# A change to a kernel

A Trainium2 kernel in Tile for eight cores. Each change is traced through the code before it is run; then its result is given, and at the end why.

## The inputs

From the reference program:

~~~python
D_MODEL = 1024
BATCH = 1
SEQ = 256
DEPTH = 2
N_A_LAYERS = DEPTH // 2
N_B_LAYERS = DEPTH - N_A_LAYERS
D_FF = 4 * D_MODEL
NORM_EPS = 1e-6
RWKV_HEAD = 64
RWKV_HEADS = D_MODEL // RWKV_HEAD
D_DECAY_LORA = 64
D_AAA_LORA = 64
D_GATE_LORA = 160
GN_EPS = 64e-5
NSA_HEADS = 16
NSA_GROUPS = 4
NSA_HPG = NSA_HEADS // NSA_GROUPS
HEAD_DIM = 64
CMP_LEN = 32
CMP_STRIDE = 16
CMP_RATIO = CMP_LEN // CMP_STRIDE
SLC_LEN = 64
SLC_RATIO = SLC_LEN // CMP_STRIDE
TOP_N = 16
WINDOW = 512
PHI_HIDDEN = 128
Q_BLOCK = 64
N_KV_SLOTS = 6
FORCED_SCORE = 1e4
NEG_INF = -1e30
kernel_name = 'hybrid_rwkv7_nsa_yoco'
~~~

## The kernel

This version passes the check below. Parts that the changes do not touch are left out, as marked.

~~~python
import math
from contextlib import ExitStack
import numpy as np
import ml_dtypes
import concourse.bass as bass
import concourse.tile as tile
from concourse import mybir
AF = mybir.ActivationFunctionType
ALU = mybir.AluOpType
AX = mybir.AxisListType
BF = mybir.dt.bfloat16
F32 = mybir.dt.float32
ET = mybir.EngineType
G8 = [list(range(8))]
ALL = ("core_a", "core_b", "hbm")
EPS = 1e-6
# ... lines 17 to 19 left out
def input_shard_spec():
    col = (None, None, ALL)
    vec = (None, ALL)
    return {
# ... lines 24 to 32 left out
        "rw_wb": col, "rw_ab": col, "rw_gb": col,
        "rw_rk": (None, ALL, None),
    }
def _constants():
# ... lines 37 to 40 left out
    blk = (s[:, None] // 8) == (s[None, :] // 8)
    parts = {}
    parts["ident"] = np.eye(128)
    parts["ones"] = np.full((128, 128), 1.0 / 1024)
    parts["blk"] = same * 1.0
# ... lines 46 to 48 left out
    parts["mdT"] = (same & lt & blk) * 1.0
    parts["mst"] = (same & lt) * 1.0
    parts["mof"] = (same & lt.T & ~blk) * 1.0
# ... lines 52 to 58 left out
    for k, v in parts.items():
        names[k] = (off, v.shape[1])
        off += v.shape[1]
        cols.append(v)
    return np.concatenate(cols, 1).astype(ml_dtypes.bfloat16), names
def bc(ap, axis, n):
    a = ap.unsqueeze(axis)
    shp = list(a.shape)
    shp[axis] = n
    return a.to_broadcast(shp)
def kernel(tc, ins, outs, dbg=None):
    nc = tc.nc
    V, S, P, T, SP = nc.vector, nc.scalar, nc.gpsimd, nc.tensor, nc.sync
    out = outs[0]
    def dump(name, ap):
# ... lines 74 to 80 stand in the diff
        def phase(name):
            stk.close()
            cur[0] = stk.enter_context(tc.sbuf_pool(name=name, bufs=1, reuse_waits="tile"))
        def st(shape, dt=BF, name=None, keep=False, tag=None, bufs=1):
            cnt[0] += 1
            kw = {"tag": tag, "bufs": bufs} if tag else {}
            return (sb if keep else cur[0]).tile(list(shape), dt, name=name or f"t{cnt[0]}", **kw)
        def ps(shape, dt=F32):
# ... lines 89 to 169 stand in the diff
        def rsq(o, i, e):
            S.activation(out=o, in_=i, func=AF.Ln, bias=e)
            S.activation(out=o, in_=o, func=AF.Exp, scale=-0.5)
        def rstd_of(src, eps=EPS):
            sq = st([128, 8, 32])
            S.activation(out=sq[:], in_=src, func=AF.Square)
            p = ps([128, 32])
            for j in range(8):
                T.matmul(p[:], K("ones"), sq[:, j, :], start=j == 0, stop=j == 7)
# ... lines 179 to 303 stand in the diff
        P.tensor_scalar(sK[:], ta[:], vh[:, 3:4], omk[:], ALU.mult, ALU.add)
        k2 = st([128, 4, 64], F32)
        V.tensor_tensor(k2[:].rearrange("p c t -> p (c t)"), kps[:], sK[:], ALU.mult)
        qq = st([128, 4, 64], F32)
        V.scalar_tensor_tensor(qq[:].rearrange("p c t -> p (c t)"), ta[:], 1.0,
                               E2[:].rearrange("p c t -> p (c t)"), ALU.add, ALU.mult)
# ... lines 310 to 313 left out
        for t_ in (bd, kd, kkd, vbd):
            P.memset(t_[:], 0.0)
# ... lines 316 to 322 left out
            V.scalar_tensor_tensor(half(bd, h), hp(kkn, h), -0.5, hp(qq, h), ALU.mult, ALU.mult)
        for h in range(2):
# ... lines 325 to 342 stand in the diff
        for c_ in range(4):
            T.matmul(pNT[:, c_, :], bd[:, c_, :], kkd[:, c_, :], start=True, stop=True)
# ... lines 345 to 348 left out
        ptk = ps([128, 4, 128], BF)
        for c_ in range(4):
            T.transpose(ptk[:, c_, :], kkd[:, c_, :], ident)
        ptv = ps([128, 4, 128], BF)
        for c_ in range(4):
            T.transpose(ptv[:, c_, :], vbd[:, c_, :], ident)
        def mask4(name):
            return bc(K(name), 1, 4)
# ... lines 357 to 362 left out
        for h in range(2):
            S.copy(out=hp(Vst, h), in_=half(ptv, h))
        for h in range(2):
            S.copy(out=F0[h * 64:(h + 1) * 64, :, 64:128], in_=half(ptk, h))
        VB = st([128, 4, 128], name="VB")
        S.copy(out=VB[:], in_=ptv[:])
        pNd = ps([128, 4, 128], BF)
        for c_ in range(4):
            T.transpose(pNd[:, c_, :], NTd[:, c_, :], ident)
        S.copy(out=Nd[:], in_=pNd[:])
# ... lines 373 to 377 left out
        def mm4(lhsT, rhs, add=None, dt=F32, n=128):
            p = ps([128, 4, n])
            for c_ in range(4):
                if add is not None:
                    T.matmul(p[:, c_, :], ident, add[:, c_, :], start=True, stop=False)
                T.matmul(p[:, c_, :], lhsT[:, c_, :], rhs[:, c_, :], start=add is None, stop=True)
            return p
        def ev2(p, n=128):
            o = st([128, 4, n], tag="ev", bufs=8)
            V.tensor_copy(o[:, 0:2, :], p[:, 0:2, :])
            S.copy(out=o[:, 2:4, :], in_=p[:, 2:4, :])
# ... lines 389 to 391 left out
        EN = ev2(mm4(NTd, Nof, Nof))
        F1 = ev2(mm4(NTd, F0, F0))
# ... lines 394 to 405 stand in the diff
        EE4T = ev2(mm4(EE2, EE2T))
        F5 = ev2(mm4(EE2T, F4, F4))
        ptb, ptd = ps([128, 4, 128], BF), ps([128, 4, 128], BF)
        for c_ in range(3):
            T.transpose(ptb[:, c_, :], bd[:, c_, :], ident)
            T.transpose(ptd[:, c_, :], kd[:, c_, :], ident)
        bdt, kdt = st([128, 3, 128], name="bdt"), st([128, 3, 128], name="kdt")
        S.copy(out=bdt[:], in_=ptb[:, 0:3, :])
        S.copy(out=kdt[:], in_=ptd[:, 0:3, :])
        pR = ps([128, 2, 4, 64])
        for i, src in enumerate((bd, kd)):
            for c_ in range(4):
                T.matmul(pR[:, i, c_, :], src[:, c_, :], rd[:, c_, :], start=True, stop=True)
        RT = st([128, 2, 4, 64], name="RT")
        V.tensor_tensor(RT[:].rearrange("p a c t -> p (a c) t"), pR[:].rearrange("p a c t -> p (a c) t"),
                        bc(K("minc"), 1, 8), ALU.mult)
# ... lines 422 to 425 left out
        P.memset(UB[:], 0.0)
        P.memset(XB[:], 0.0)
        for h in range(2):
            (V.tensor_copy, S.copy)[h](out=half(XB, h), in_=F6[h * 64:(h + 1) * 64, :, 64:128])
        V.tensor_copy(U0[:], F6[:, :, 0:64])
        for h in range(2):
            P.tensor_copy(half(UB, h), hp(U0, h))
        pT = ps([128, 2, 128])
        for i, c_ in enumerate((1, 2)):
            T.matmul(pT[:, i, :], ident, ident, start=True, stop=False)
            T.matmul(pT[:, i, :], XB[:, c_, :], bdt[:, c_, :], start=False, stop=True)
        TT = st([128, 2, 128], name="TT")
        S.copy(out=TT[:], in_=pT[:])
# ... lines 439 to 443 left out
        for c_ in range(3):
            T.matmul(pP[:, c_, :], ident, rd[:, c_ + 1, :], start=True, stop=False)
# ... lines 446 to 452 left out
        S.copy(out=PT[:], in_=pP[:])
        SB = st([128, 3, 128], name="SB")
        P.memset(SB[:], 0.0)
        for i in range(2):
            p = ps([128, 64])
            T.matmul(p[:], TT[:, i, :], Sst[i][:], start=True, stop=True)
            V.scalar_tensor_tensor(Sst[i + 1][:], p[:], E1[:, i + 1, 64:65], Hs[:, i, :], ALU.mult, ALU.add)
        for i in range(3):
            for h in range(2):
                P.tensor_copy(SB[h * 64:(h + 1) * 64, i, h * 64:(h + 1) * 64], hp(Sst[i], h))
        pg = ps([128, 256])
        T.matmul(pg[:], gb0[:], sg1[:], start=True, stop=False)
        T.matmul(pg[:], gb1[:], sg2[:], start=False, stop=True)
        pbo = ps([128, 256])
        T.matmul(pbo[:], K("blk"), rkk[:], start=True, stop=True)
        Pg = st([128, 256], F32)
        S.activation(out=Pg[:], in_=pg[:], func=AF.Copy, scale=vf[:, 4:5])
        Qg = st([128, 256], F32)
        V.tensor_tensor(Qg[:], pbo[:], vsb[:], ALU.mult)
        V.scalar_tensor_tensor(Qg[:], Qg[:], vf[:, 5:6], pg[:], ALU.add, ALU.mult)
# ... lines 473 to 479 left out
        S.copy(out=yb[:], in_=pY[:].rearrange("p c t -> p (c t)"))
        dump("y", yb[:])
        pc = ps([128, 256])
        T.matmul(pc[:], K("cen"), yb[:], start=True, stop=True)
        ysq = st([128, 256])
        S.activation(out=ysq[:], in_=pc[:], func=AF.Square)
        pv = ps([128, 256])
        T.matmul(pv[:], K("blk64"), ysq[:], start=True, stop=True)
        gr = st([128, 256], F32)
        rsq(gr[:], pv[:], epsc[:, 1:2])
        V.tensor_tensor(gr[:], gr[:], Pg[:], ALU.mult)
        V.tensor_tensor(gr[:], pc[:], gr[:], ALU.mult)
# ... lines 492 to 537 stand in the diff
            P.tensor_tensor(t_[:], mod[:, m, :], ng[:, g_, :], ALU.mult)
            gg[nm] = t_
        sca = {}
        for nm, m, g_ in (("m0", 2, ng[:, 2, :]), ("q", 5, ng[:, 4, :]), ("m1", 8, ng[:, 6, :]), ("kv", 11, kvg[:])):
            t_ = st([128, 8], F32)
            V.scalar_tensor_tensor(t_[:], mod[:, m, :], 1.0, g_, ALU.add, ALU.mult)
            sca[nm] = t_
        shb = {}
        for nm, m in (("m0", 1), ("q", 4), ("m1", 7), ("kv", 10)):
            t_ = st([128, 8])
            P.tensor_copy(t_[:], mod[:, m, :])
            shb[nm] = t_
        def fold_up(l, key):
            up = ups[l]
            pb = ps([128, 4])
            uv = up[:].rearrange("k j (p m) -> k j m p", m=4)
            for m in range(4):
                for j in range(8):
# ... lines 556 to 566 stand in the diff
        pb = ps([128, 5])
        brow = ps([1, 134])
        kv5 = kvw[:].rearrange("p j (s n) -> p j s n", s=6)
        for i, s_ in enumerate((0, 1, 2, 4)):
            for hf in range(2):
                for j in range(8):
                    T.matmul(pb[hf * 64:(hf + 1) * 64, i:i + 1], kv5[:, j, s_, :], shb["kv"][:, j:j + 1],
                             start=j == 0, stop=j == 7)
        for j in range(8):
            T.matmul(pb[:, 4:5], qw[:, j, 0:128], shb["q"][:, j:j + 1], start=j == 0, stop=j == 7)
        for (o, w_, sh_) in ((0, kv5[:, :, 3, :], "kv"), (64, kv5[:, :, 5, :], "kv"), (128, qw[:, :, 128:134], "q")):
# ... lines 578 to 582 left out
        bq8 = st([128, 1], F32)
        V.tensor_scalar(bq8[:], bkv[:, 4:5], 0.125, None, ALU.mult)
# ... lines 585 to 594 stand in the diff
            e.tensor_scalar(kvf[:, j, 256:512].rearrange("p (a b n) -> p a b n", a=2, b=2), src, a_kv, None, ALU.mult)
            e.tensor_scalar(vtf[:, j, 0:128].rearrange("p (a n) -> p a n", a=2), kv5[:, j, 3:6:2, :], a_kv, None, ALU.mult)
# ... lines 597 to 665 stand in the diff
                T.matmul(p[:], w[:, j, col:col + 128], xa[:, :, j, :], start=j == 0, stop=j == 7)
            return p[:].rearrange("p r t -> p (r t)")
        kc2 = st([128, 2, 256], name="kc2")
        for i in range(2):
            p = fproj(kvf, i * 128)
            S.activation(out=kc2[0:64, i, :], in_=p[0:64, :], func=AF.Identity, bias=bkv[0:64, i:i + 1])
            V.tensor_scalar(kc2[64:128, i, 0:255], p[64:128, 1:256], bkv[64:128, i:i + 1], None, ALU.add)
        qT = st([128, 256], name="qT")
        p = fproj(qf, 0)
        S.activation(out=qT[:], in_=p, func=AF.Identity, bias=bq8[:], scale=0.125)
        ksw = st([128, 2, 256], name="ksw")
        for i in range(2):
            p = fproj(kvf, 256 + i * 128)
            V.tensor_scalar(ksw[:, i, :], p, bkv[:, 2 + i:3 + i], None, ALU.add)
        xc = st([128, 8, 256], name="xc")
        for j in range(8):
            (V if j % 2 else P).tensor_copy(xc[:, j, :].rearrange("p (r t) -> p r t", t=32), xa[:, :, j, :])
        ones1 = st([1, 128], F32)
        P.memset(ones1[:], 1.0)
        vtok = st([128, 2, 128], name="vtok")
        gat = st([128, 2, 6], F32, "gat")
        for b in range(2):
            p = ps([128, 134])
            T.matmul(p[:], ones1[:], browb[:], start=True, stop=False)
# ... lines 690 to 697 stand in the diff
                T.matmul(pz[:, i, :], cw1[:, i, l, :], kc2[:, i, 2 * l:2 * l + 225:16], start=l == 0, stop=l == 15)
# ... lines 699 to 709 stand in the diff
        T.matmul(pk[:], cw2[:, 0:2, :].rearrange("p a n -> p (a n)"), gz[:, 0, :], start=True, stop=True)
        pvc = ps([15, 64])
        T.matmul(pvc[:], gz[:, 1, :], cw2[:, 2, :], start=True, stop=True)
# ... lines 713 to 715 left out
        S.copy(out=vcm[:], in_=pvc[:])
        pS = [[ps([128, 512]) for _ in range(2)] for _ in range(2)]
        for h in range(2):
            for br in range(2):
                p = pS[h][br]
                T.matmul(p[:, 0:128], ident, K("caus"), start=True, stop=False)
                T.matmul(p[:, 0:128], hp(qT, h)[:, 0:128], hp(ksw, h)[:, br, 0:128], start=False, stop=True)
                T.matmul(p[:, 128:256], hp(qT, h)[:, 128:256], hp(ksw, h)[:, br, 0:128], start=True, stop=True)
                T.matmul(p[:, 256:384], ident, K("caus"), start=True, stop=False)
# ... lines 725 to 728 left out
        for h in range(2):
            for br in range(2):
                for qb in range(2):
                    sl = slice(0, 128) if qb == 0 else slice(128, 384)
                    V.tensor_reduce(mx[:, h, br, qb:qb + 1], pS[h][br][:, sl], AX.X, ALU.max, negate=True)
                    S.activation(out=Pm[:, h, br, sl], in_=pS[h][br][:, sl], func=AF.Exp,
                                 bias=mx[:, h, br, qb:qb + 1], accum_out=sm[:, h, br, qb:qb + 1])
        V.tensor_scalar(sm[:], sm[:], 1e-30, None, ALU.max)
        V.reciprocal(sm[:], sm[:])
        gv = gat[:].rearrange("p b (h g) -> p h g b", g=3)
# ... lines 739 to 744 left out
        pC = [ps([128, 2, 15]) for _ in range(2)]
# ... lines 746 to 752 left out
        V.tensor_reduce(cmx[:], cs_[:], AX.X, ALU.max)
        V.tensor_tensor(cs_[:], cs_[:], bc(cmx[:], 3, 15), ALU.subtract)
        S.activation(out=cs_[:], in_=cs_[:], func=AF.Exp)
        cmk = bc(K("cm")[:, 0:30].rearrange("p (b n) -> p b n", b=2), 1, 2)
        V.tensor_tensor(cs_[:], cs_[:], cmk, ALU.mult)
        csm = st([128, 2, 2], F32)
        V.tensor_reduce(csm[:], cs_[:], AX.X, ALU.add)
        V.tensor_scalar(csm[:], csm[:], 1e-30, None, ALU.max)
        V.reciprocal(csm[:], csm[:])
        V.tensor_tensor(csm[:], csm[:], gv[:, :, 0, :], ALU.mult)
        Pc = st([128, 2, 2, 15])
        V.tensor_tensor(Pc[:], cs_[:], bc(csm[:], 3, 15), ALU.mult)
        PTt = st([128, 2, 2, 384], name="PTt")
        for h in range(2):
            for br in range(2):
                p = ps([128, 384], BF)
                for i in range(3):
                    T.transpose(p[:, i * 128:(i + 1) * 128], Pm[:, h, br, i * 128:(i + 1) * 128], ident)
                (V.tensor_copy, S.copy)[br](out=PTt[:, h, br, :], in_=p[:])
        pcT = ps([15, 2, 2, 128], BF)
        for h in range(2):
            for qb in range(2):
                T.transpose(pcT[:, h, qb, :], Pc[:, h, qb, :], ident)
# ... lines 776 to 789 left out
        oT1 = st([128, 256], name="oT1")
        V.tensor_copy(oT1[:], pO[:])
# ... lines 792 to 800 stand in the diff
        V.tensor_copy(xb[:], x4[:])
        pf = ps([32, 8, 128], BF)
        for j in range(8):
            T.transpose(pf[:, j, :], xb[:, j, :], ident)
# ... lines 805 to 807 left out
        S.copy(out=fv[:, 4:8, :], in_=pf[:, 4:8, :])
        fA = st([32, 8, 1024], name="fA")
        gather(fA[:], fin[:])
        SP.dma_start(out=out[0].rearrange("(r t) n -> t r n", t=32), in_=fA[:])
        stk.close()
~~~

## The check

Each version is built for the chip and then run in the instruction-level simulator with its race detector on. The run must end, and the outputs must be finite and agree with the reference within bounds. A version can fail by a data race, a semaphore race, a deadlock, NaN or inf, wrong values, a read of memory that it has not written, or a refusal by the build. The simulator fills memory that was never written with NaN and refuses most reads of bytes that still belong to an earlier tile. Tile gives a tile its slot at its first write; tiles of one tag take their slots in the order in which the code first writes them, while other ready work may be reordered; a deadlock over slots is found when the kernel is built.

## Change 1, to the kernel above

~~~diff
--- before.py
+++ after.py
@@ -74,7 +74,7 @@
         if dbg is not None and name in dbg:
             SP.dma_start(out=dbg[name][tuple(slice(None) for _ in ap.shape)], in_=ap)
     with tc.sbuf_pool(name="sb", bufs=1) as sb, tc.psum_pool(name="pp", bufs=1) as pp, \
-            tc.manual_schedule(engines={ET.PE, ET.SP}):
+            tc.manual_schedule(engines={ET.PE, ET.SP, ET.Activation}):
         cnt = [0]
         cur = [sb]
         stk = ExitStack()
@@ -89,81 +89,120 @@
             cnt[0] += 1
             return pp.tile(list(shape), dt, name=f"p{cnt[0]}", tag="ps", bufs=8)
         def load(t_ap, src):
-            SP.dma_start(out=t_ap, in_=src)
+            return SP.dma_start(out=t_ap, in_=src)
+        def gate(later, earlier):
+            tc.add_manual_dep(later.ins, earlier.ins.name,
+                              mybir.DependencyInfo(mybir.DependencyClass.Sync, mybir.DependencyReason.DATA),
+                              reason="load window")
         def gather(dst, src, pat="R p f -> S p R f", a2a=False):
             with tc.collective(replica_groups=G8, shared_outs=[dst], sems=1) as cc:
                 (r,) = cc.sems
                 kw = {"rearrange": pat} if a2a else {"repeat": pat}
                 inc = cc.remote_dma_broadcast_einops(dst, src, remote_sem=r, **kw)
                 cc.wait_inc(r, inc, acquire=[dst])
+                return cc.last_trigger
         A2A = "R p S f -> S p R f"
         carr, cn = _constants()
         cdram = nc.inline_tensor(carr, name="consts")
         cst = st([128, carr.shape[1]], name="cst")
         xF = st([128, 8, 32], F32, "xF")
-        abias = st([128, 12, 8], name="abias")
-        ng = st([128, 8, 8], name="ng")
+        prow = st([29, 1024], name="prow")
+        pv = st([128, 29, 8], F32, name="pv")
         wos, ups, downs = [], [], []
-        for l in range(1):
-            wo = st([128, 8, 1024], name=f"wo{l}")
-            up = st([128, 8, 512], name=f"up{l}")
-            dn = st([128, 4, 1024], name=f"dn{l}")
-            wos.append(wo); ups.append(up); downs.append(dn)
+        def big(l):
+            wos.append(st([128, 8, 1024], name=f"wo{l}"))
+            ups.append(st([128, 8, 512], name=f"up{l}"))
+            downs.append(st([128, 4, 1024], name=f"dn{l}"))
+        big(0)
+        big(1)
+        kvw = st([128, 8, 384], name="kvw")
+        qw = st([128, 8, 134], name="qw")
+        pos = st([16, 2, 128], name="pos")
+        cw1 = st([128, 2, 16, 128], name="cw1")
+        cw2 = st([128, 3, 64], name="cw2")
         oA = st([128, 8, 32], name="oA0")
         mod = st([128, 12, 8], F32, "mod")
         phase("phA")
         xt = st([32, 1024], name="xt")
         cT = st([128, 1], name="cT")
         adaA = st([128, 2048], name="adaA")
+        aw = ins["ada_w"]
         load(xt[:], ins["x"][0])
+        load(cst[:, 0:256], cdram[:, 0:256])
         load(cT[:], ins["c"].rearrange("o p -> p o"))
-        load(cst[:], cdram[:, :])
-        aw = ins["ada_w"]
         load(adaA[:], aw[0, :, 0:2048])
-        mu = st([128, 6, 8], name="mu")
-        load(abias[:], ins["ada_b"].rearrange("l (m p j) -> p (l m) j", p=128, j=8))
-        load(ng[:], ins["norm_g"].rearrange("l i (p j) -> p (l i) j", j=8))
-        load(mu[:], ins["rw_mu"].rearrange("o i (p j) -> p (o i) j", j=8))
-        lor = st([128, 8, 288], name="lor")
-        load(lor[:, :, 0:64], ins["rw_wa"][0].rearrange("(p j) n -> p j n", j=8))
-        load(lor[:, :, 64:128], ins["rw_aa"][0].rearrange("(p j) n -> p j n", j=8))
-        load(lor[:, :, 128:288], ins["rw_ga"][0].rearrange("(p j) n -> p j n", j=8))
+        load(prow[0:12, :], ins["ada_b"].rearrange("l (m n) -> (l m) n", n=1024))
+        load(prow[12:20, :], ins["norm_g"].rearrange("l i n -> (l i) n"))
+        load(prow[20:26, :], ins["rw_mu"][0])
+        load(prow[26:28, :], ins["kv_ada_b"].rearrange("(m n) -> m n", n=1024))
+        load(prow[28:29, :], ins["kv_norm_g"].rearrange("(o n) -> o n", o=1))
         rkv = st([128, 3, 8, 128], name="rkv")
-        for i, nm in enumerate(("rw_r", "rw_k", "rw_v")):
-            load(rkv[:, i], ins[nm][0].rearrange("(p j) n -> p j n", j=8))
+        lwa = st([128, 8, 64], name="lwa")
+        laa = st([128, 8, 64], name="laa")
+        lga = st([128, 8, 160], name="lga")
+        vrow = st([7, 128], name="vrow")
+        load(lwa[:], ins["rw_wa"][0].rearrange("(p j) n -> p j n", j=8))
+        load(laa[:], ins["rw_aa"][0].rearrange("(p j) n -> p j n", j=8))
+        load(rkv[:, 1], ins["rw_k"][0].rearrange("(p j) n -> p j n", j=8))
+        for i, nm in enumerate(("rw_w0", "rw_a0", "rw_kk", "rw_ka", "rw_lng", "rw_lnb")):
+            load(vrow[i:i + 1, :], ins[nm][:, :])
+        load(vrow[6:7, :], ins["rw_rk"].rearrange("o h k -> o (h k)"))
         wab = st([128, 128], name="wab")
-        load(wab[0:64, :], ins["rw_wb"][0])
-        load(wab[64:128, :], ins["rw_ab"][0])
         gb0 = st([128, 128], name="gb0")
         gb1 = st([32, 128], name="gb1")
-        load(gb0[:], ins["rw_gb"][0, 0:128])
-        load(gb1[:], ins["rw_gb"][0, 128:160])
-        vec = st([128, 7], name="vec")
-        for i, nm in enumerate(("rw_w0", "rw_a0", "rw_kk", "rw_ka", "rw_lng", "rw_lnb")):
-            load(vec[:, i:i + 1], ins[nm].rearrange("o p -> p o"))
-        load(vec[:, 6:7], ins["rw_rk"].rearrange("o h (k u) -> (o h k) u", u=1))
         adaB = st([128, 4096], name="adaB")
-        load(adaB[:], aw[0, :, 2048:6144])
         adaC = st([128, 6144], name="adaC")
-        load(adaC[:], aw[1, :, :])
         adaD = st([128, 2048], name="adaD")
-        load(adaD[:], ins["kv_ada_w"][:, :])
-        kvb = st([128, 2, 8], name="kvb")
-        kvg = st([128, 8], name="kvg", keep=True)
-        load(kvb[:], ins["kv_ada_b"].rearrange("(m p j) -> p m j", p=128, j=8))
-        load(kvg[:], ins["kv_norm_g"].rearrange("(p j) -> p j", j=8))
-        load(wos[0][:], ins["rw_o"][0].rearrange("(k p) n -> p k n", p=128))
-        load(ups[0][:], ins["mlp_up"][0].rearrange("(p j) n -> p j n", j=8))
-        load(downs[0][:], ins["mlp_down"][0].rearrange("(p m) n -> p m n", m=4))
+        def loads_1(dep):
+            gate(load(rkv[:, 0], ins["rw_r"][0].rearrange("(p j) n -> p j n", j=8)), dep)
+            load(wab[0:64, :], ins["rw_wb"][0])
+            load(wab[64:128, :], ins["rw_ab"][0])
+            load(rkv[:, 2], ins["rw_v"][0].rearrange("(p j) n -> p j n", j=8))
+            load(cst[:, 256:], cdram[:, 256:])
+            load(lga[:], ins["rw_ga"][0].rearrange("(p j) n -> p j n", j=8))
+            load(adaB[:, 0:2048], aw[0, :, 2048:4096])
+            load(adaB[:, 2048:4096], aw[0, :, 4096:6144])
+            for q in range(3):
+                load(adaC[:, q * 2048:(q + 1) * 2048], aw[1, :, q * 2048:(q + 1) * 2048])
+            load(adaD[:], ins["kv_ada_w"][:, :])
+            load(gb0[:], ins["rw_gb"][0, 0:128])
+            load(gb1[:], ins["rw_gb"][0, 128:160])
+        def ld_big(l, wname):
+            wsrc = (ins["rw_o"][0] if l == 0 else ins["nsa_wo"][0]).rearrange("(k p) n -> p k n", p=128)
+            out_ = [load(wos[l][:, 2 * q:2 * q + 2], wsrc[:, 2 * q:2 * q + 2]) for q in range(4)]
+            usrc = ins["mlp_up"][l].rearrange("(p j) n -> p j n", j=8)
+            out_ += [load(ups[l][:, 4 * q:4 * q + 4], usrc[:, 4 * q:4 * q + 4]) for q in range(2)]
+            dsrc = ins["mlp_down"][l].rearrange("(p m) n -> p m n", m=4)
+            out_ += [load(downs[l][:, 2 * q:2 * q + 2], dsrc[:, 2 * q:2 * q + 2]) for q in range(2)]
+            return out_
+        def loads_kv(dep):
+            pid = SP.partition_id()
+            kvsrc = ins["kv_w"].rearrange("(p j) (s n) -> p j s n", j=8, s=6)
+            for s_ in range(6):
+                i_ = load(kvw[:, :, s_ * 64:(s_ + 1) * 64], kvsrc[:, :, s_, bass.ds((pid // 2) * 64, 64)])
+                if s_ == 0:
+                    gate(i_, dep)
+            qsrc = ins["nsa_wqg"][0].rearrange("(p j) n -> p j n", j=8)
+            load(qw[:, :, 0:128], qsrc[:, :, bass.ds(pid * 128, 128)])
+            load(qw[:, :, 128:134], qsrc[:, :, bass.ds(pid * 6 + 1024, 6)])
+        def loads_cw(dep):
+            gate(load(pos[:, 0, :], ins["cmp_pos_k"].rearrange("(l o) d -> l (o d)", o=2)), dep)
+            load(pos[:, 1, :], ins["cmp_pos_v"].rearrange("(l o) d -> l (o d)", o=2))
+            load(cw1[:, 0], ins["cmp_k_w1"].rearrange("(l p) n -> p l n", p=128))
+            load(cw1[:, 1], ins["cmp_v_w1"].rearrange("(l p) n -> p l n", p=128))
+            load(cw2[:, 0, :], ins["cmp_k_w2"][:, :])
+            load(cw2[:, 1, :], ins["cmp_k_w2"][:, :])
+            load(cw2[:, 2, :], ins["cmp_v_w2"][:, :])
         def K(name, rows=128):
             o, n = cn[name]
             return cst[0:rows, o:o + n]
         ident = K("ident")
+        S.preload_act_table_set("natural_log_exp_and_others")
         psx = ps([128, 8, 32], BF)
         xv = xt[:].rearrange("t (p j) -> t j p", j=8)
         for j in range(8):
             T.transpose(psx[:, j, :], xv[:, j, :], ident[0:32, 0:32])
-        S.copy(out=xF[:], in_=psx[:])
+        V.tensor_copy(xF[:], psx[:])
         epsc = st([128, 3], F32, keep=True)
         for i, v_ in enumerate((EPS, GN_EPS, 15 * math.log(2.0))):
             P.memset(epsc[:, i:i + 1], v_)
@@ -179,125 +218,117 @@
             r = st([128, 32], F32)
             rsq(r[:], p[:], epsc[:, 0:1])
             return r
-        def normed(src, r):
-            o = st([128, 8, 32])
-            V.tensor_tensor(o[:], src, bc(r[:], 1, 8), ALU.mult)
-            return o
-        xn0 = normed(xF[:], rstd_of(xF[:]))
-        xnA = st([128, 8, 8, 32], name="xnA0")
-        gather(xnA[:].rearrange("p r j t -> p r (j t)"), xn0[:].rearrange("p j t -> p (j t)"))
         cth = st([128, 1], F32)
-        S.activation(out=cth[:], in_=cT[:], func=AF.Tanh, scale=0.5)
-        cs2 = st([128, 1], F32)
-        V.tensor_scalar(cs2[:], cth[:], 0.5, 0.5, ALU.mult, ALU.add)
+        V.tensor_scalar(cth[:], cT[:], -80.0, None, ALU.max)
+        S.activation(out=cth[:], in_=cth[:], func=AF.Exp, scale=-1.0)
+        V.tensor_scalar(cth[:], cth[:], 1.0, None, ALU.add)
+        V.reciprocal(cth[:], cth[:])
         csil = st([128, 1])
-        V.tensor_tensor(csil[:], cs2[:], cT[:], ALU.mult)
+        V.tensor_tensor(csil[:], cth[:], cT[:], ALU.mult)
         def ada(p, col, w, nm):
             wv = w.rearrange("k (m p j) -> k m j p", p=128, j=8)
             for m in range(nm):
                 for j in range(8):
                     T.matmul(p[:, col + m * 8 + j:col + m * 8 + j + 1], wv[:, m, j, :], csil[:],
                              start=True, stop=True)
+        mine = st([128, 144], F32, name="mine")
+        r0 = rstd_of(xF[:])
+        V.tensor_tensor(mine[:, 0:128].bitcast(BF).rearrange("p (j t) -> p j t", t=32), xF[:], bc(r0[:], 1, 8), ALU.mult)
+        S.preload_act_table_set("exp_and_others")
         pa = ps([128, 16])
         ada(pa, 0, adaA[:], 2)
-        m1 = st([128, 16], F32)
-        V.tensor_copy(m1[:], pa[:])
-        m1A = st([128, 8, 16], F32)
-        gather(m1A[:], m1[:])
+        V.tensor_copy(mine[:, 128:144], pa[:])
+        xm = st([128, 8, 144], F32, name="xm")
+        trg = gather(xm[:], mine[:])
+        loads_1(trg)
+        xnA = xm[:, :, 0:128].bitcast(BF).rearrange("p r (j t) -> p r j t", t=32)
+        m1A = xm[:, :, 128:144]
+        ppv = [ps([128, 4, 30], BF) for _ in range(2)]
+        prv = prow[:].rearrange("r (p j) -> r j p", j=8)
+        for j in range(8):
+            T.transpose(ppv[j // 4][:, j % 4, 0:29], prv[:, j, :], ident[0:29, 0:29])
+        for q in range(2):
+            V.tensor_copy(pv[:, :, 4 * q:4 * q + 4], ppv[q][:, :, 0:29].rearrange("p j r -> p r j"))
+        abias, ng, mu, kvb, kvg = pv[:, 0:12, :], pv[:, 12:20, :], pv[:, 20:26, :], pv[:, 26:28, :], pv[:, 28, :]
+        vf = st([128, 7], F32)
+        pvr = ps([128, 8], BF)
+        T.transpose(pvr[:, 0:7], vrow[:], ident[0:7, 0:7])
+        V.tensor_copy(vf[:], pvr[:, 0:7])
+        vh = st([128, 4], F32)
+        P.tensor_scalar(vh[:], vf[:, 0:4], 0.5, None, ALU.mult)
+        omk = st([128, 1], F32)
+        P.tensor_scalar(omk[:], vh[:, 3:4], -1.0, 1.0, ALU.mult, ALU.add)
+        wl1 = st([128, 8, 128], name="wl1")
+        wl2 = st([128, 8, 128], name="wl2")
+        W2 = st([128, 3, 8, 128], name="W2")
+        lg2 = st([128, 8, 160], name="lg2")
+        V.tensor_tensor(wl2[:, :, 0:64], lwa[:], bc(mu[:, 1, :], 2, 64), ALU.mult)
+        V.tensor_tensor(wl2[:, :, 64:128], laa[:], bc(mu[:, 4, :], 2, 64), ALU.mult)
+        S.copy(out=wl1[:, :, 0:64], in_=lwa[:])
+        S.copy(out=wl1[:, :, 64:128], in_=laa[:])
+        for j in range(8):
+            S.activation(out=W2[:, 1, j, :], in_=rkv[:, 1, j, :], func=AF.Copy, scale=mu[:, 2, j:j + 1])
+        V.tensor_tensor(W2[:, 0], rkv[:, 0], bc(mu[:, 0, :], 2, 128), ALU.mult)
+        P.tensor_tensor(W2[:, 2], rkv[:, 2], bc(mu[:, 3, :], 2, 128), ALU.mult)
+        P.tensor_tensor(lg2[:], lga[:], bc(mu[:, 5, :], 2, 160), ALU.mult)
         mod0 = st([128, 16], F32)
-        V.tensor_reduce(mod0[:], m1A[:].rearrange("p r c -> p c r"), AX.X, ALU.add)
+        V.tensor_reduce(mod0[:], m1A.rearrange("p r c -> p c r"), AX.X, ALU.add)
         V.tensor_tensor(mod0[:], mod0[:], abias[:, 0:2, :].rearrange("p m j -> p (m j)"), ALU.add)
         B0 = mod0[:, 0:8]
         A0 = st([128, 8], F32)
         V.scalar_tensor_tensor(A0[:], mod0[:, 8:16], 1.0, ng[:, 0, :], ALU.add, ALU.mult)
-        W1 = st([128, 3, 8, 128], name="W1")
-        W2 = st([128, 3, 8, 128], name="W2")
-        for i, mi in enumerate((0, 2, 3)):
-            e = P if i == 2 else V
-            e.tensor_tensor(W2[:, i], rkv[:, i], bc(mu[:, mi, :], 2, 128), ALU.mult)
-            e.tensor_tensor(W1[:, i], rkv[:, i], W2[:, i], ALU.subtract)
-        hown = st([128, 8, 32], F32)
-        V.tensor_tensor(hown[:], xn0[:], bc(A0[:], 2, 32), ALU.mult)
-        V.tensor_tensor(hown[:], hown[:], bc(B0, 2, 32), ALU.add)
         Hp = st([128, 8, 257], name="Hp")
+        Dp = st([128, 8, 256], name="Dp")
         V.memset(Hp[:, :, 0:1], 0.0)
-        mh, nh = [], []
-        for e, i in ((V, 1), (P, 4), (V, 5)):
-            a = st([128, 8, 32])
-            b = st([128, 8, 32])
-            e.tensor_tensor(a[:], hown[:], bc(mu[:, i, :], 2, 32), ALU.mult)
-            e.tensor_tensor(b[:], hown[:], a[:], ALU.subtract)
-            mh.append(a)
-            nh.append(b)
-        pl = ps([128, 4, 32])
-        pl2 = ps([32, 2, 32])
-        for u, src in ((0, nh), (1, mh)):
-            for (p, lo, hi, c0, i) in ((pl[0:64, u, :], 0, 64, 0, 0), (pl[64:128, u, :], 64, 128, 0, 1),
-                                       (pl[:, 2 + u, :], 128, 256, 0, 2), (pl2[:, u, :], 256, 288, 0, 2)):
-                for j in range(8):
-                    T.matmul(p, lor[:, j, lo:hi], src[i][:, j, :], start=j == 0, stop=j == 7)
-        lm = st([128, 6, 32])
-        P.memset(lm[:], 0.0)
-        S.copy(out=lm[:, 0:4, :], in_=pl[:])
-        V.tensor_copy(lm[0:32, 4:6, :], pl2[:])
-        lA = st([128, 8, 6, 32], name="lA")
-        gather(lA[:].rearrange("p r b t -> p r (b t)"), lm[:].rearrange("p b t -> p (b t)"))
         for j in range(8):
-            e = V if j % 2 == 0 else P
-            V.tensor_scalar(Hp[:, j, 1:257].rearrange("p (r t) -> p r t", t=32), xnA[:, :, j, :],
-                            A0[:, j:j + 1], B0[:, j:j + 1], ALU.mult, ALU.add)
-        def proj(i):
-            p = ps([128, 256])
+            hj = Hp[:, j, 1:257].rearrange("p (r t) -> p r t", t=32)
+            if j % 3 == 2:
+                S.activation(out=hj, in_=xnA[:, :, j, :], func=AF.Identity, bias=B0[:, j:j + 1], scale=A0[:, j:j + 1])
+            else:
+                V.tensor_scalar(hj, xnA[:, :, j, :], A0[:, j:j + 1], B0[:, j:j + 1], ALU.mult, ALU.add)
+        for j in range(0, 8, 2):
+            V.tensor_tensor(Dp[:, j:j + 2], Hp[:, j:j + 2, 0:256], Hp[:, j:j + 2, 1:257], ALU.subtract)
+        def proj(w1, w2, m=128):
+            p = ps([m, 256])
             for j in range(8):
-                T.matmul(p[:], W1[:, i, j, :], Hp[:, j, 1:257], start=j == 0, stop=False)
-                T.matmul(p[:], W2[:, i, j, :], Hp[:, j, 0:256], start=False, stop=j == 7)
+                T.matmul(p[:], w1[:, j], Hp[:, j, 1:257], start=j == 0, stop=False)
+            for j in range(8):
+                T.matmul(p[:], w2[:, j], Dp[:, j], start=False, stop=j == 7)
             return p
-        kps = proj(1)
-        rps = proj(0)
-        hid = st([128, 3, 256], name="hid")
-        for b in range(3):
-            e = V if b == 0 else P
-            rows = 32 if b == 2 else 128
-            hv = hid[0:rows, b, :].rearrange("p (r t) -> p r t", t=32)
-            p1, p2 = lA[0:rows, :, 2 * b, :], lA[0:rows, :, 2 * b + 1, :]
-            e.tensor_tensor(hv[:, :, 1:32], p1[:, :, 1:32], p2[:, :, 0:31], ALU.add)
-            e.tensor_tensor(hv[:, 1:8, 0:1], p1[:, 1:8, 0:1], p2[:, 0:7, 31:32], ALU.add)
-            e.tensor_copy(hv[:, 0:1, 0:1], p1[:, 0:1, 0:1])
+        pl = proj(wl1, wl2)
         thw = st([64, 256])
-        S.activation(out=thw[:], in_=hid[0:64, 0, :], func=AF.Tanh)
-        vf = st([128, 7], F32)
-        P.tensor_copy(vf[:], vec[:])
-        vh = st([128, 4], F32)
-        P.tensor_scalar(vh[:], vf[:, 0:4], 0.5, None, ALU.mult)
-        omk = st([128, 1], F32)
-        P.tensor_scalar(omk[:], vh[:, 3:4], -1.0, 1.0, ALU.mult, ALU.add)
+        S.activation(out=thw[:], in_=pl[0:64, :], func=AF.Tanh)
+        ha = st([128, 256])
+        V.tensor_copy(ha[64:128, :], pl[64:128, :])
+        kps = proj(rkv[:, 1], W2[:, 1])
         pzw = ps([128, 256])
         T.matmul(pzw[:], wab[0:64, :], thw[:], start=True, stop=True)
         pza = ps([128, 256])
-        T.matmul(pza[:], wab[64:128, :], hid[64:128, 0, :], start=True, stop=True)
-        vps = proj(2)
+        T.matmul(pza[:], wab[64:128, :], ha[64:128, :], start=True, stop=True)
         tw = st([128, 256], F32)
         S.activation(out=tw[:], in_=pzw[:], func=AF.Tanh, bias=vh[:, 0:1], scale=0.5)
         ta = st([128, 256], F32)
         S.activation(out=ta[:], in_=pza[:], func=AF.Tanh, bias=vh[:, 1:2], scale=0.5)
+        S.preload_act_table_set("natural_log_exp_and_others")
         onesf = st([128, 64], F32)
         P.memset(onesf[:], 1.0)
         csu = st([128, 4, 64], F32)
         for c_ in range(4):
             V.tensor_tensor_scan(csu[:, c_, :], onesf[:], tw[:, c_ * 64:(c_ + 1) * 64], 0.0, ALU.add, ALU.add)
+        ksq = st([128, 256])
+        S.activation(out=ksq[:], in_=kps[:], func=AF.Square, scale=vf[:, 2:3])
+        pss = ps([128, 256])
+        T.matmul(pss[:], K("blk"), ksq[:], start=True, stop=True)
+        rps = proj(rkv[:, 0], W2[:, 0])
+        rn = st([128, 256], F32)
+        V.tensor_scalar(rn[:], pss[:], 1e-24, None, ALU.max)
+        S.activation(out=rn[:], in_=rn[:], func=AF.Ln, scale=2.0 ** 30)
+        S.activation(out=rn[:], in_=rn[:], func=AF.Exp, scale=-0.5, bias=epsc[:, 2:3])
         E1 = st([128, 4, 65], F32)
         P.memset(E1[:, :, 0:1], 1.0)
         S.activation(out=E1[:, :, 1:65], in_=csu[:], func=AF.Exp, scale=-KAP)
         E2 = st([128, 4, 64], F32)
         S.activation(out=E2[:], in_=csu[:], func=AF.Exp, scale=KAP)
-        ksq = st([128, 256])
-        S.activation(out=ksq[:], in_=kps[:], func=AF.Square, scale=vf[:, 2:3])
-        pss = ps([128, 256])
-        T.matmul(pss[:], K("blk"), ksq[:], start=True, stop=True)
-        rn = st([128, 256], F32)
-        V.tensor_scalar(rn[:], pss[:], 1e-24, None, ALU.max)
-        S.activation(out=rn[:], in_=rn[:], func=AF.Ln, scale=2.0 ** 30)
-        S.activation(out=rn[:], in_=rn[:], func=AF.Exp, scale=-0.5, bias=epsc[:, 2:3])
         kkn = st([128, 4, 64], F32)
         V.scalar_tensor_tensor(kkn[:].rearrange("p c t -> p (c t)"), kps[:], vf[:, 2:3], rn[:], ALU.mult, ALU.mult)
         sK = st([128, 256], F32)
@@ -325,18 +356,12 @@
             (V, P)[h].tensor_tensor(half(kd, h), hp(k2, h), hp(E2, h), ALU.mult)
         rd = st([128, 4, 64], name="rd")
         V.tensor_tensor(rd[:], rps[:].rearrange("p (c t) -> p c t", t=64), E1[:, :, 1:65], ALU.mult)
+        vps = proj(rkv[:, 2], W2[:, 2])
         vpv = vps[:].rearrange("p (c t) -> p c t", t=64)
         for h in range(2):
             S.copy(out=half(vbd, h), in_=hp(vpv, h))
         vsb = st([128, 256], F32)
         S.copy(out=vsb[:], in_=vps[:])
-        sg1 = st([128, 256])
-        sg2 = st([32, 256])
-        tg = st([128, 2, 256], F32)
-        S.activation(out=tg[:, 0, :], in_=hid[:, 1, :], func=AF.Tanh, scale=0.5)
-        S.activation(out=tg[0:32, 1, :], in_=hid[0:32, 2, :], func=AF.Tanh, scale=0.5)
-        P.tensor_scalar(sg1[:], tg[:, 0, :], 0.5, 0.5, ALU.mult, ALU.add)
-        P.tensor_scalar(sg2[:], tg[0:32, 1, :], 0.5, 0.5, ALU.mult, ALU.add)
         rkk = st([128, 256])
         V.scalar_tensor_tensor(rkk[:], k2[:].rearrange("p c t -> p (c t)"), vf[:, 6:7], rps[:], ALU.mult, ALU.mult)
         pNT, pN, pAk = ps([128, 4, 128]), ps([128, 4, 128]), ps([128, 4, 128])
@@ -394,12 +419,39 @@
         N4T = ev2(mm4(N2, N2T))
         EN = ev2(mm4(N2T, EN, EN))
         F2 = ev2(mm4(N2T, F1, F1))
+        sg1 = st([128, 256])
+        sg2 = st([32, 256])
+        tg = st([128, 2, 256], F32)
+        pg1 = proj(lga[:, :, 0:128], lg2[:, :, 0:128])
+        pg2 = proj(lga[:, :, 128:160], lg2[:, :, 128:160], 32)
+        V.tensor_scalar(tg[:, 0, :], pg1[:], -80.0, None, ALU.max)
+        V.tensor_scalar(tg[0:32, 1, :], pg2[:], -80.0, None, ALU.max)
+        S.activation(out=tg[:, 0, :], in_=tg[:, 0, :], func=AF.Exp, scale=-1.0)
+        S.activation(out=tg[0:32, 1, :], in_=tg[0:32, 1, :], func=AF.Exp, scale=-1.0)
+        P.tensor_scalar(tg[:, 0, :], tg[:, 0, :], 1.0, None, ALU.add)
+        P.tensor_scalar(tg[0:32, 1, :], tg[0:32, 1, :], 1.0, None, ALU.add)
+        V.reciprocal(tg[:, 0, :], tg[:, 0, :])
+        V.reciprocal(tg[0:32, 1, :], tg[0:32, 1, :])
+        P.tensor_copy(sg1[:], tg[:, 0, :])
+        P.tensor_copy(sg2[:], tg[0:32, 1, :])
         EE = ev2(mm4(N4T, EN, EN))
         F3 = ev2(mm4(N4T, F2, F2))
         pet = ps([128, 4, 128], BF)
         for c_ in range(4):
             T.transpose(pet[:, c_, :], EE[:, c_, :], ident)
         EEt = ev2(pet)
+        pa2 = ps([128, 96])
+        ada(pa2, 0, adaB[:], 4)
+        ada(pa2, 32, adaC[:], 6)
+        ada(pa2, 80, adaD[:], 2)
+        m2 = st([128, 96], F32)
+        S.copy(out=m2[:], in_=pa2[:])
+        m2A = st([128, 8, 96], F32)
+        trg = gather(m2A[:], m2[:])
+        gate(ld_big(0, "rw_o")[0], trg)
+        V.tensor_reduce(mod[:].rearrange("p m j -> p (m j)"), m2A[:].rearrange("p r c -> p c r"), AX.X, ALU.add)
+        P.tensor_tensor(mod[:, 0:10, :], mod[:, 0:10, :], abias[:, 2:12, :], ALU.add)
+        P.tensor_tensor(mod[:, 10:12, :], mod[:, 10:12, :], kvb[:], ALU.add)
         EE2 = ev2(mm4(EEt, EE))
         EE2T = ev2(mm4(EE, EEt))
         F4 = ev2(mm4(EEt, F3, F3))
@@ -492,46 +544,8 @@
         oT = st([128, 256], name="oT")
         V.tensor_tensor(oT[:], gr[:], Qg[:], ALU.add)
         dump("oT", oT[:])
-        gather(oA[:], oT[:].rearrange("p (s t) -> p s t", t=32), A2A, True)
-        pa2 = ps([128, 96])
-        ada(pa2, 0, adaB[:], 4)
-        ada(pa2, 32, adaC[:], 6)
-        ada(pa2, 80, adaD[:], 2)
-        m2 = st([128, 96], F32)
-        S.copy(out=m2[:], in_=pa2[:])
-        m2A = st([128, 8, 96], F32)
-        gather(m2A[:], m2[:])
-        V.tensor_reduce(mod[:].rearrange("p m j -> p (m j)"), m2A[:].rearrange("p r c -> p c r"), AX.X, ALU.add)
-        P.tensor_tensor(mod[:, 0:10, :], mod[:, 0:10, :], abias[:, 2:12, :], ALU.add)
-        P.tensor_tensor(mod[:, 10:12, :], mod[:, 10:12, :], kvb[:], ALU.add)
+        loads_kv(gather(oA[:], oT[:].rearrange("p (s t) -> p s t", t=32), A2A, True))
         phase("phB")
-        for l in range(1, 2):
-            wo = st([128, 8, 1024], name=f"wo{l}")
-            up = st([128, 8, 512], name=f"up{l}")
-            dn = st([128, 4, 1024], name=f"dn{l}")
-            wos.append(wo); ups.append(up); downs.append(dn)
-        pid = SP.partition_id()
-        kvw = st([128, 8, 384], name="kvw")
-        kvsrc = ins["kv_w"].rearrange("(p j) (s n) -> p j s n", j=8, s=6)
-        for s_ in range(6):
-            load(kvw[:, :, s_ * 64:(s_ + 1) * 64], kvsrc[:, :, s_, bass.ds((pid // 2) * 64, 64)])
-        qw = st([128, 8, 134], name="qw")
-        qsrc = ins["nsa_wqg"][0].rearrange("(p j) n -> p j n", j=8)
-        load(qw[:, :, 0:128], qsrc[:, :, bass.ds(pid * 128, 128)])
-        load(qw[:, :, 128:134], qsrc[:, :, bass.ds(pid * 6 + 1024, 6)])
-        pos = st([16, 2, 128], name="pos")
-        load(pos[:, 0, :], ins["cmp_pos_k"].rearrange("(l o) d -> l (o d)", o=2))
-        load(pos[:, 1, :], ins["cmp_pos_v"].rearrange("(l o) d -> l (o d)", o=2))
-        cw1 = st([128, 2, 16, 128], name="cw1")
-        load(cw1[:, 0], ins["cmp_k_w1"].rearrange("(l p) n -> p l n", p=128))
-        load(cw1[:, 1], ins["cmp_v_w1"].rearrange("(l p) n -> p l n", p=128))
-        cw2 = st([128, 3, 64], name="cw2")
-        load(cw2[:, 0, :], ins["cmp_k_w2"][:, :])
-        load(cw2[:, 1, :], ins["cmp_k_w2"][:, :])
-        load(cw2[:, 2, :], ins["cmp_v_w2"][:, :])
-        load(wos[1][:], ins["nsa_wo"][0].rearrange("(k p) n -> p k n", p=128))
-        load(ups[1][:], ins["mlp_up"][1].rearrange("(p j) n -> p j n", j=8))
-        load(downs[1][:], ins["mlp_down"][1].rearrange("(p m) n -> p m n", m=4))
         gg = {}
         for nm, m, g_ in (("a0", 0, 1), ("m0", 3, 3), ("a1", 6, 5), ("m1", 9, 7)):
             t_ = st([128, 8], F32)
@@ -556,11 +570,65 @@
                     T.matmul(pb[:, m:m + 1], uv[:, j, m, :], shb[key][:, j:j + 1], start=j == 0, stop=j == 7)
             b = st([128, 4], F32)
             V.tensor_copy(b[:], pb[:])
+            return b
+        def wo_proj(l, oAll):
+            p = ps([128, 8, 32])
+            wv = wos[l][:].rearrange("k c (p j) -> k c j p", j=8)
             for j in range(8):
-                (V if j % 2 else P).tensor_scalar(up[:, j, :], up[:, j, :], sca[key][:, j:j + 1], None, ALU.mult)
-            return b
+                for k in range(8):
+                    T.matmul(p[:, j, :], wv[:, k, j, :], oAll[:, k, :], start=k == 0, stop=k == 7)
+            return p
+        def residual(yp, x, g):
+            t1 = st([128, 8, 32], F32)
+            V.tensor_tensor(t1[:], yp, bc(g[:], 2, 32), ALU.mult)
+            r = rstd_of(yp)
+            V.tensor_tensor(t1[:], t1[:], bc(r[:], 1, 8), ALU.mult)
+            xo = st([128, 8, 32], F32)
+            V.tensor_tensor(xo[:], x, t1[:], ALU.add)
+            return xo
+        def norm_gather(x, nm, key=None):
+            if key:
+                xs = st([128, 8, 32], F32)
+                V.tensor_tensor(xs[:], x[:], bc(sca[key][:], 2, 32), ALU.mult)
+            else:
+                xs = x
+            r = rstd_of(x[:])
+            xn = st([128, 8, 32])
+            V.tensor_tensor(xn[:], xs[:], bc(r[:], 1, 8), ALU.mult)
+            xa = st([128, 8, 8, 32], name=nm)
+            return xa, gather(xa[:].rearrange("p r j t -> p r (j t)"), xn[:].rearrange("p j t -> p (j t)"))
+        def mlp(l, xa, bup, mid=None):
+            uv = ups[l][:].rearrange("k j (p m) -> k j m p", m=4)
+            hs = st([128, 4, 256])
+            rl = st([128, 4, 256])
+            for m in range(4):
+                p = ps([128, 8, 32])
+                for j in range(8):
+                    T.matmul(p[:], uv[:, j, m, :], xa[:, :, j, :], start=j == 0, stop=j == 7)
+                S.activation(out=rl[:, m, :], in_=p[:].rearrange("p r t -> p (r t)"), func=AF.Relu, bias=bup[:, m:m + 1])
+                V.tensor_tensor(hs[:, m, :], rl[:, m, :], rl[:, m, :], ALU.mult)
+            if mid:
+                mid()
+            snd = st([128, 8, 8, 32])
+            dv = downs[l][:].rearrange("k m (p j) -> k m j p", j=8)
+            for jj in range(4):
+                p = ps([128, 2, 8, 32])
+                for u in range(2):
+                    for m in range(4):
+                        T.matmul(p[:, u], dv[:, m, jj * 2 + u, :], hs[:, m, :], start=m == 0, stop=m == 3)
+                for u in range(2):
+                    (V.tensor_copy, S.copy)[u](out=snd[:, :, jj * 2 + u, :], in_=p[:, u])
+            rc = st([128, 8, 256])
+            gather(rc[:], snd[:].rearrange("p s j t -> p s (j t)"), A2A, True)
+            p = ps([128, 8, 32])
+            for r in range(8):
+                T.matmul(p[:].rearrange("p j t -> p (j t)"), ident, rc[:, r, :], start=r == 0, stop=r == 7)
+            return p
+        yp = wo_proj(0, oA)
+        x1 = residual(yp[:], xF[:], gg["a0"])
+        xa, trg = norm_gather(x1, "xnA1", "m0")
+        loads_cw(trg)
         bup0 = fold_up(0, "m0")
-        bup1 = fold_up(1, "m1")
         kvf = st([128, 8, 512], name="kvf")
         vtf = st([128, 8, 134], name="vtf")
         qf = st([128, 8, 128], name="qf")
@@ -585,10 +653,8 @@
         browb = st([1, 134], F32)
         V.tensor_copy(browb[:], brow[:])
         for j in range(8):
-            e = V if j % 2 else P
+            e = V
             a_kv = sca["kv"][:, j:j + 1]
-            for q_, s_ in ((0, 0), (2, 2)):
-                pass
             src = bc(kv5[:, j, 0:2, :], 2, 2)
             e.tensor_scalar(kvf[:, j, 0:256].rearrange("p (a b n) -> p a b n", a=2, b=2), src, a_kv, None, ALU.mult)
             src = bc(kv5[:, j, 2:5:2, :], 2, 2)
@@ -597,69 +663,11 @@
             a_q = sca["q"][:, j:j + 1]
             e.tensor_scalar(vtf[:, j, 128:134], qw[:, j, 128:134], a_q, None, ALU.mult)
             e.tensor_scalar(qf[:, j, :], qw[:, j, 0:128], a_q, None, ALU.mult)
-        ppos = ps([128, 2, 16], BF)
-        for i in range(2):
-            T.transpose(ppos[:, i, :], pos[:, i, :], ident[0:16, 0:16])
-        posT = st([128, 2, 16])
-        V.tensor_copy(posT[:], ppos[:])
-        pcb = ps([128, 2])
-        for i in range(2):
-            for l in range(16):
-                T.matmul(pcb[:, i:i + 1], cw1[:, i, l, :], posT[:, i, l:l + 1], start=l == 0, stop=l == 15)
-        cbias = st([128, 2], F32)
-        V.tensor_copy(cbias[:], pcb[:])
-        def wo_proj(l, oAll):
-            p = ps([128, 8, 32])
-            wv = wos[l][:].rearrange("k c (p j) -> k c j p", j=8)
-            for j in range(8):
-                for k in range(8):
-                    T.matmul(p[:, j, :], wv[:, k, j, :], oAll[:, k, :], start=k == 0, stop=k == 7)
-            return p
-        def residual(yp, x, g):
-            t1 = st([128, 8, 32], F32)
-            V.tensor_tensor(t1[:], yp, bc(g[:], 2, 32), ALU.mult)
-            r = rstd_of(yp)
-            V.tensor_tensor(t1[:], t1[:], bc(r[:], 1, 8), ALU.mult)
-            xo = st([128, 8, 32], F32)
-            V.tensor_tensor(xo[:], x, t1[:], ALU.add)
-            return xo
-        def norm_gather(x, nm):
-            xn = normed(x[:], rstd_of(x[:]))
-            xa = st([128, 8, 8, 32], name=nm)
-            gather(xa[:].rearrange("p r j t -> p r (j t)"), xn[:].rearrange("p j t -> p (j t)"))
-            return xa
-        def mlp(l, xa, bup):
-            uv = ups[l][:].rearrange("k j (p m) -> k j m p", m=4)
-            hs = st([128, 4, 256])
-            rl = st([128, 4, 256])
-            for m in range(4):
-                p = ps([128, 8, 32])
-                for j in range(8):
-                    T.matmul(p[:], uv[:, j, m, :], xa[:, :, j, :], start=j == 0, stop=j == 7)
-                S.activation(out=rl[:, m, :], in_=p[:].rearrange("p r t -> p (r t)"), func=AF.Relu, bias=bup[:, m:m + 1])
-                V.tensor_tensor(hs[:, m, :], rl[:, m, :], rl[:, m, :], ALU.mult)
-            snd = st([128, 8, 8, 32])
-            dv = downs[l][:].rearrange("k m (p j) -> k m j p", j=8)
-            for jj in range(4):
-                p = ps([128, 2, 8, 32])
-                for u in range(2):
-                    for m in range(4):
-                        T.matmul(p[:, u], dv[:, m, jj * 2 + u, :], hs[:, m, :], start=m == 0, stop=m == 3)
-                for u in range(2):
-                    (V.tensor_copy, S.copy)[u](out=snd[:, :, jj * 2 + u, :], in_=p[:, u])
-            rc = st([128, 8, 256])
-            gather(rc[:], snd[:].rearrange("p s j t -> p s (j t)"), A2A, True)
-            p = ps([128, 8, 32])
-            for r in range(8):
-                T.matmul(p[:].rearrange("p j t -> p (j t)"), ident, rc[:, r, :], start=r == 0, stop=r == 7)
-            return p
-        yp = wo_proj(0, oA)
-        x1 = residual(yp[:], xF[:], gg["a0"])
-        xa = norm_gather(x1, "xnA1")
         yp = mlp(0, xa, bup0)
         x2 = residual(yp[:], x1[:], gg["m0"])
         dump("x2", x2[:])
-        xa = norm_gather(x2, "xnA2")
+        xa, trg = norm_gather(x2, "xnA2")
+        gate(ld_big(1, "nsa_wo")[0], trg)
         def fproj(w, col):
             p = ps([128, 8, 32])
             for j in range(8):
@@ -690,8 +698,21 @@
             for j in range(8):
                 T.matmul(p[:], xc[:, j, b * 128:(b + 1) * 128], vtf[:, j, :], start=False, stop=j == 7)
             V.tensor_copy(vtok[:, b, :], p[:, 0:128])
-            S.activation(out=gat[:, b, :], in_=p[:, 128:134], func=AF.Tanh, scale=0.5)
-        V.tensor_scalar(gat[:], gat[:], 0.5, 0.5, ALU.mult, ALU.add)
+            V.tensor_scalar(gat[:, b, :], p[:, 128:134], -80.0, None, ALU.max)
+            S.activation(out=gat[:, b, :], in_=gat[:, b, :], func=AF.Exp, scale=-1.0)
+        V.tensor_scalar(gat[:], gat[:], 1.0, None, ALU.add)
+        V.reciprocal(gat[:], gat[:])
+        ppos = ps([128, 2, 16], BF)
+        for i in range(2):
+            T.transpose(ppos[:, i, :], pos[:, i, :], ident[0:16, 0:16])
+        posT = st([128, 2, 16])
+        V.tensor_copy(posT[:], ppos[:])
+        pcb = ps([128, 2])
+        for i in range(2):
+            for l in range(16):
+                T.matmul(pcb[:, i:i + 1], cw1[:, i, l, :], posT[:, i, l:l + 1], start=l == 0, stop=l == 15)
+        cbias = st([128, 2], F32)
+        V.tensor_copy(cbias[:], pcb[:])
         pz = ps([128, 2, 15])
         for i in range(2):
             for l in range(16):
@@ -699,11 +720,12 @@
         uz = st([128, 2, 15], F32)
         V.tensor_tensor(uz[:], pz[:], bc(cbias[:], 2, 15), ALU.add)
         u3 = st([128, 2, 15], F32)
-        V.tensor_tensor(u3[:], uz[:], uz[:], ALU.mult)
-        V.tensor_scalar(u3[:], u3[:], 0.044715, 1.0, ALU.mult, ALU.add)
-        V.tensor_tensor(u3[:], u3[:], uz[:], ALU.mult)
-        S.activation(out=u3[:], in_=u3[:], func=AF.Tanh, scale=math.sqrt(2.0 / math.pi))
-        V.tensor_scalar(u3[:], u3[:], 0.5, 0.5, ALU.mult, ALU.add)
+        V.scalar_tensor_tensor(u3[:], uz[:], 0.044715, uz[:], ALU.mult, ALU.mult)
+        V.scalar_tensor_tensor(u3[:], u3[:], 1.0, uz[:], ALU.add, ALU.mult)
+        V.tensor_scalar(u3[:], u3[:], -50.0, None, ALU.max)
+        S.activation(out=u3[:], in_=u3[:], func=AF.Exp, scale=-2.0 * math.sqrt(2.0 / math.pi))
+        V.tensor_scalar(u3[:], u3[:], 1.0, None, ALU.add)
+        V.reciprocal(u3[:], u3[:])
         gz = st([128, 2, 15])
         V.tensor_tensor(gz[:], u3[:], uz[:], ALU.mult)
         pk = ps([128, 15])
@@ -792,9 +814,10 @@
         dump("oT1", oT1[:])
         oA1 = st([128, 8, 32], name="oA1")
         gather(oA1[:], oT1[:].rearrange("p (s t) -> p s t", t=32), A2A, True)
+        bup1 = fold_up(1, "m1")
         yp = wo_proj(1, oA1)
         x3 = residual(yp[:], x2[:], gg["a1"])
-        xa = norm_gather(x3, "xnA3")
+        xa, _ = norm_gather(x3, "xnA3", "m1")
         yp = mlp(1, xa, bup1)
         x4 = residual(yp[:], x3[:], gg["m1"])
         xb = st([128, 8, 32])
~~~

### Trace

1. Hunks in order.
- `manual_schedule` gains `ET.Activation`.
- `load` and `gather` return instructions, and `gate` adds a Sync dependency.
- Layer 1's wo/up/dn, plus kvw, qw, pos, cw1 and cw2, move to `sb`.
- Parameter vectors arrive as rows in `prow` [29,1024] and `vrow` [7,128].
- Loads are split into windows.
- The first two gathers merge into `mine`/`xm` (144 fp32 per partition).
- The mix uses `Hp` and `Dp`, and the lora gather goes.
- The gate branch and the ada gather move into the solve.
- `up` is no longer scaled in place; `norm_gather` scales x instead.
- wo_proj 0 precedes the fold work.
- Tanh sigmoids become Exp plus reciprocal.
- The `posT`/`pcb` work moves down, and `bup1` moves after the oA1 A2A.

2. Row transposes. The 29 rows of `prow` are 0:12, 12:20, 20:26, 26:28 and 28:29, each written by one load. `prv = "r (p j) -> r j p"` gives row element p*8+j, the same order as the old `(m p j)`. Output `ppv[j // 4][:, j % 4, 0:29]` is bf16 with an odd count. The Trainium skill's PSUM page says an odd 2-byte transpose zeroes the half-word after the last element. That is column 29 of a 30-wide row. The row pitch is 60 bytes, a multiple of 4, so j=0 starts at 0, j=1 at 60 and j=3 at 180, all word aligned. The read takes 0:29 only. `pvr[:, 0:7]` spills into column 7, which nothing reads. Closed.

3. Names. `pv` is rebound later to `ps([128, 256])`. Does that break `ng` or `kvg`? They are access patterns taken before, over a tile made before `phase("phA")`, hence in `sb`. `ng[:, 2, :]` and `kvg[:]` in phase B remain valid. The new `gg` and `sca` reads have the old shapes.

4. Constants. `cst[:, 0:256]` comes first. `parts` begins ident (0:128), ones (128:256). The early users are the x transposes (`ident`), `rstd_of` (`K("ones")`) and the row transposes. `K("blk")` is column 256 on, first used at `pss`. Its load `cst[:, 256:]` in `loads_1` is traced before that matmul. Every byte has a writer first.

5. Packed gather. `mine[:, 0:128].bitcast(BF)` is 256 bf16 = 8*32, and columns 128:144 take `pa`. Both are written before `gather(xm[:], mine[:])`. `xm[:, :, 0:128].bitcast(BF)` is [128,8,256] with a pitch of 288 bf16 and splits into (j t) as written. A pair of finite bf16 values viewed as fp32 has the high one's exponent, so it is finite. The copy has one dtype on both sides, so no cast occurs.

6. Mix algebra. Old: (w−mu w)·H[t] + mu w·H[t−1]. New: w·H[t] + mu w·(H[t−1]−H[t]). `Dp[:, j:j+2] = Hp[..., 0:256] − Hp[..., 1:257]`, with column 0 zero from the memset. At t=0 this gives −H[0], and the total is (w−mu w)H[0], as before. j runs over pairs 0, 2, 4 and 6. Mu indices are wa 1, aa 4, ga 5, r 0, k 2, v 3, as before. In `proj` the start is on j==0 of the first loop and the stop on j==7 of the second: 16 matmuls, one group, 1 KiB. With m=32 `pg2` is [32,256], and `sg2` is [32,256].

7. Lower-half operands. `pl[64:128]` goes to `ha[64:128]`, and the matmul pairs `wab[64:128]` with `ha[64:128]`: the same rows. `thw` is [64,256] with `wab[0:64]`. `ha[0:64]` is never read.

8. Sigmoids. c is clamped at −80: exp(80) is about 5.5e34, finite; plus 1, reciprocal, times c gives SiLU. `tg` and `gat` follow the same form. Rows 32:128 of `tg[:, 1]` are not touched. GELU: (0.044715u·u + 1)u, clamped at −50, gives exp(79.8), also finite; sigmoid(2z) equals 0.5+0.5tanh(z). Each V instruction with a PSUM source has only one tensor input from PSUM.

9. In-order ACT. Could ACT block PE while PE blocks ACT? PSUM tiles in order: psx1, rstd2, pa3, ppv4–5, pvr6, pl7, kps8, pzw9, pza10, pss11, rps12, vps13, pNT14, pN15, pAk16. Each finds a slot at the latest when the tile eight back and those before it are freed: pzw with psx (V copy), pza with tile 2 (the Ln of `rsq`), rps with ppv0 (V), pAk with kps. The readers of kps are `ksq` and `kkn`, and the latter needs pss and rn, both from earlier PE work. Tile 20 finds a slot at the latest when rps and the tiles before it are freed; the readers of rps, `rd` and `rkk`, need E1 and k2, also earlier. ACT order thw, tw, ta, ksq, rn, E1 never names a PE result later than the one PE needs it for.

10. Middle of the solve. After F2 come pg1, pg2, EE, F3, pet, pa2. ACT meets the two Exps, then the evictions, then `S.copy(out=m2[:], in_=pa2[:])`. That copy waits for the adaB/C/D loads, which wait only for the first trigger. `ev` tiles keep their former order, since the new tiles have their own tags. V waits for m2A in its reduce, and P for the sums. m2 needs none of these, so no loop.

11. Gates. SP is in order, and `loads_1` waits for the trigger of the first gather, which needs xt, cT, adaA and cst 0:256, all queued earlier on SP. `ld_big(0)` waits for the m2A trigger, whose inputs are in `loads_1`. `loads_kv` waits for the oT gather. Does oT need wos or kvw? It does not. `loads_cw` waits for xnA1, which needs wos[0], in `ld_big(0)`. fold_up and the mlp need ups[0], also there. kvw is read after its load. `ld_big(1)` waits for xnA2, and wos[1] is first read afterwards. All gates point backward. The argument order of `add_manual_dep` (later, earlier name) and the returned `cc.last_trigger` rest on builder behaviour not printed.

12. MLP scaling. Old: (up·sca)ᵀxn + upᵀshb. New: upᵀ(xn·sca) + upᵀshb. `r = rstd_of(x[:])` uses unscaled x, and `xs` carries sca. The kv gather passes no key, and kvf, vtf and qf keep their scaling. `fold_up(1, "m1")` reads unscaled ups[1], loaded by then. Correct.

13. Space. `sb` now holds 65,536 for the six big tiles, 17,376 for kvw, qw, pos, cw1 and cw2, 2,976 for prow and pv, 1,952 for xF, oA, mod and epsc, plus `cst`, about 3 KiB: near 91,000. Phase A, printed: loads 42,528; the first gather block 5,888; weights and Hp/Dp 21,216; decay and key tiles 12,064; bd to rkk 6,144; `ev` 8,192; gate and m2 6,528. That is 102,560. The remaining solve and output tiles are partly in left-out lines and come to around 15 to 20 KB. The sum lies close to the limit of about 208 KiB, and the exact total cannot be formed. This is a real risk of a refusal.

14. Phase B reuse. xnA1, kvf and the rest take phase A addresses. `phase("phB")` closes the pool with `reuse_waits="tile"`, and SP now loads nothing into phase B tiles. The late loads write `sb` tiles first used there. The removed phase-B loads leave no wait behind.

15. Weighing. No wrong index, unwritten read or wait cycle was found. The riskiest new access is the bitcast view of `xm`, closed by the `gather(xm[:], mine[:])` that precedes it with both parts of `mine` written. Open points are SBUF space in phase A, first, and the semantics of the gate on a collective trigger, second. Neither is shown to fail by the printed lines, so the forecast is a pass with moderate confidence.

Verdict before the run: it passes the check (chance of passing: 66 in 100).

### Result

The version passed the check.

## Why change 1 passed

A near version produced NaN or inf:

~~~text
concourse.bass_interp.WorkerFailure: Worker process crashed during simulation: 1 (exit code 1)
Worker 1 raised bass_rust.NonfiniteError: mine_176 has 7 nan elements, 0.01898871527777778%
~~~

From that version to this one (the hunks that bear on the fault; 4 others are left out):

~~~diff
--- before.py
+++ after.py
@@ -231,16 +232,16 @@
                     T.matmul(p[:, col + m * 8 + j:col + m * 8 + j + 1], wv[:, m, j, :], csil[:],
                              start=True, stop=True)
-        mine = st([128, 288], name="mine")
+        mine = st([128, 144], F32, name="mine")
         r0 = rstd_of(xF[:])
-        V.tensor_tensor(mine[:, 0:256].rearrange("p (j t) -> p j t", t=32), xF[:], bc(r0[:], 1, 8), ALU.mult)
+        V.tensor_tensor(mine[:, 0:128].bitcast(BF).rearrange("p (j t) -> p j t", t=32), xF[:], bc(r0[:], 1, 8), ALU.mult)
         S.preload_act_table_set("exp_and_others")
         pa = ps([128, 16])
         ada(pa, 0, adaA[:], 2)
-        V.tensor_copy(mine[:, 256:288].bitcast(F32), pa[:])
-        xm = st([128, 8, 288], name="xm")
+        V.tensor_copy(mine[:, 128:144], pa[:])
+        xm = st([128, 8, 144], F32, name="xm")
         trg = gather(xm[:], mine[:])
         loads_1(trg)
-        xnA = xm[:, :, 0:256].rearrange("p r (j t) -> p r j t", t=32)
-        m1A = xm[:, :, 256:288].bitcast(F32)
+        xnA = xm[:, :, 0:128].bitcast(BF).rearrange("p r (j t) -> p r j t", t=32)
+        m1A = xm[:, :, 128:144]
         ppv = [ps([128, 4, 30], BF) for _ in range(2)]
         prv = prow[:].rearrange("r (p j) -> r j p", j=8)
~~~

The place most easily broken is the merged first gather, which carries bf16 activations and fp32 ada partial sums in one tile. The near version declared `mine = st([128, 288], name="mine")`, in bf16, and wrote the sums through `mine[:, 256:288].bitcast(F32)`. Each fp32 value then stands there as two bf16 elements. The lower one is mantissa bits, which can have an all-ones exponent field and a nonzero fraction, a bf16 NaN, although the fp32 number is finite.

The message fits this: 128 × 288 = 36,864 elements, and 7 / 36,864 is the printed 0.01898871527777778%. The checker therefore counted over the bf16 shape.

This version declares `mine = st([128, 144], F32, name="mine")`. The sums in `mine[:, 128:144]` are read as what they are. Each pair of activations in `mine[:, 0:128].bitcast(BF)` forms one fp32 word whose exponent field lies in the upper bf16, so a finite upper element makes a finite word. `xm` has the same dtype, and both readers go back to the right views.

The deciding rule is a finiteness test on the operand that the gather reads, in the dtype of the view that reads it; the gather reads `mine[:]` with no bitcast, so in bf16, which fits the message's count. The near bytes were likely right after both bitcasts, since the gather only moves them; that is not run on a chip. Four hunks between the two versions are not printed, but the message names `mine`, and the printed hunk changes its dtype.

The trace in hindsight. The forecast was right. Step 5 decided it: it says that "the high one's exponent" governs the fp32 view, and names both writers of `mine`. It did not consider the opposite layout, the one that failed.

Step 9 is false in "The readers of kps are `ksq` and `kkn`": `k2` reads it as well, in `kps[:], sK[:], ALU.mult`. Its other inputs come from `ta`, `vh` and `omk`, so the wait cycle stays closed. The printed sums of step 13 recount correctly; `cst` and the remaining 15 to 20 KB rested on left-out lines. The pass settles the space doubt, and shows that the gates on `cc.last_trigger`, whose semantics step 11 left open, build and run without deadlock.

To carry over. When a change packs two dtypes into one tile through `bitcast`, check every element in the dtype of each view through which an instruction or a DMA reads it, which is the tile's declared dtype where the read takes no bitcast, as in `gather(xm[:], mine[:])`: finite fp32 words can hold bf16 NaN patterns in their lower halves, while pairs of finite bf16 values read as fp32 stay finite.
